# A change to a kernel

A Trainium2 kernel in raw Bass. Each change is traced through the code before it is run; then its result is given, and at the end why.

## The inputs

From the reference program:

~~~python
D_MODEL = 1024
BATCH = 1
SEQ = 512
DEPTH = 2
N_EVEN = (DEPTH + 1) // 2
N_ODD = DEPTH // 2
LRU_WIDTH = D_MODEL // 2
LRU_HEADS = 8
LRU_HEAD_DIM = LRU_WIDTH // LRU_HEADS
LRU_CONV = 4
LRU_C = 8.0
LRU_MIN_RAD = 0.9
LRU_MAX_RAD = 0.999
SC_WIDTH = D_MODEL // 2
SC_CONV = 3
EVEN_IN = 2 * LRU_WIDTH + 3 * SC_WIDTH
SGU_WIDTH = D_MODEL // 2
SGU_HEADS = 8
SGU_HEAD_DIM = SGU_WIDTH // SGU_HEADS
CHUNK = 128
FOX_HEADS = 8
FOX_HEAD_DIM = 64
FOX_WIDTH = FOX_HEADS * FOX_HEAD_DIM
Q_BLOCK = 128
ODD_IN = 2 * SGU_WIDTH + 3 * FOX_WIDTH + FOX_HEADS
D_FF = 2816
FFN_CONV = 3
EPS = 1e-6
DEPTH_2 = 1
GRID_W = 64
CTX_LEN = 256
N_MOD = 6
GDN_HEADS = 8
GDN_DK = 128
GDN_DV = 128
GDN_CONV = 5
GDN_CHUNK = 64
DT_MIN = 0.001
DT_MAX = 0.1
GDN_QKV_W = GDN_HEADS * (2 * GDN_DK + GDN_DV)
MLA_HEADS = 8
MLA_Q_LORA = 384
MLA_KV_LORA = 256
MLA_NOPE = 128
MLA_ROPE = 64
MLA_V = 128
MLA_QK = MLA_NOPE + MLA_ROPE
ROPE_THETA = 10000.0
ROPE_AXIS = MLA_ROPE // 2
ROPE_FREQS = ROPE_AXIS // 2
def setup_inputs(seed=0):
    out = dict(first_inputs(seed))
    for name, value in second_inputs(seed + 1).items():
        if name != "x":
            out[name + "_2"] = value
    return out
def setup_inputs(seed=0):
    import zlib
    import numpy as np
    out = dict(_drawn_inputs(seed))
    spreads = {}
    factors = {'lru_ba': 7.205,
     'lru_bx': 4.539,
     'sgu_norm': 5.094,
     'fox_bf': 4.632,
     'ctx_2': 3.003,
     'b_mod_2': 4.4,
     'norm_attn_2': 8.0,
     'norm_mlp_2': 27.013,
     'gdn_out_norm_2': 21.507,
     'mla_q_a_norm_2': 22.512,
     'mla_kv_a_norm_2': 28.595,
     'q_norm_2': 8.0,
     'k_norm_2': 21.948}
    for name, (base, spread) in spreads.items():
        noise = np.random.default_rng([zlib.crc32(name.encode()), seed]).standard_normal(out[name].shape)
        drawn = base * np.exp(spread * noise) if base else spread * noise
        out[name] = jnp.asarray(drawn.astype(out[name].dtype))
    for name, factor in factors.items():
        out[name] = (out[name] * factor).astype(out[name].dtype)
    return out
~~~

## The kernel

This version passes the check below. Parts that the changes do not touch are left out, as marked.

~~~python
from contextlib import ExitStack
import numpy as np
import concourse.bass as bass
from concourse import mybir
F32, F32R, BF16, U32 = mybir.dt.float32, mybir.dt.float32r, mybir.dt.bfloat16, mybir.dt.uint32
ACT = mybir.ActivationFunctionType
ALU = mybir.AluOpType
AX = mybir.AxisListType
P = 128
T = 512
TC = 256
D = 1024
KD = D // P
# ... lines 14 to 22 left out
class Signal:
    def __init__(self, sem, base):
        self.sem = sem
        self.base = base
        self.total = 0
    def up(self, amount=1):
        self.total += amount
        return self.sem
    def count(self, n):
        return n + self.base
class Chain:
    def __init__(self, nc, ctx, name):
        self.sem = ctx.enter_context(nc.semaphore(name))
        self.n, self.loop, self.j = 0, None, 0
# ... lines 37 to 42 left out
    def up(self):
        if self.loop:
            self.j += 1
        else:
            self.n += 1
        return self.sem
    def now(self):
        return self.n if not self.loop else self.loop[0] * self.loop[1] + (self.n + self.j)
class Segment:
    def __init__(self, src, n, k, tiles, cols=None):
        self.src, self.n, self.k, self.tiles = src, n, k, tiles
        self.cols = cols or tiles * P
        self.size = k * self.cols
        self.g0 = None
class Unit:
    def __init__(self, seg, u, parity, i, turns):
        self.seg, self.u, self.turns = seg, u, turns
        self.slot = (seg.g0 + parity) % 2
        self.use = (seg.g0 + parity) // 2 + i
        self.g = u + seg.g0
        self.parity, self.turn = parity, i
class Machine:
    def __init__(self, nc, ctx):
        self.nc, self.ctx = nc, ctx
        self.signals, self.idle, self.made = {}, [], 0
# ... lines 68 to 70 left out
        for name, shape, split in (("ring", [P, 3, 2, SLOT], 6 * SLOT), ("arena", [P, ARENA], SPLIT),
# ... lines 72 to 76 left out
            if name == "ring":
                self.ring = plain
# ... lines 79 to 89 left out
        self.small = sb("small", [P, 288])
        self.gcols = sb("gcols", [P, 6, 96])
        self.mods = sb("mods", [P, 48, 2])
        self.psum = ctx.enter_context(nc.psum_tensor("psum", [P, 8, 512], F32))
# ... lines 94 to 99 stand in the diff
        self.segments, self.units = [], []
    def sig(self, name):
        if name not in self.signals:
            if not self.idle:
                self.idle.append((self.ctx.enter_context(self.nc.semaphore(f"signal{self.made}")), 0))
                self.made += 1
            self.signals[name] = Signal(*self.idle.pop(0))
        return self.signals[name]
    def sem(self, name):
        return self.sig(name).sem
    def count(self, name, n):
        return self.sig(name).count(n)
    def up(self, name, amount=1):
        return self.sig(name).up(amount)
    def end_stage(self):
        self.idle += [(s.sem, s.base + s.total) for s in self.signals.values()]
        self.signals = {}
    def at(self, offset, *shape):
        n = int(np.prod(shape))
        v = self.arena[:, offset:offset + n] if offset < ARENA else self.tail[:, offset - ARENA:offset - ARENA + n]
        if len(shape) == 2:
            v = v.rearrange("p (a b) -> p a b", b=shape[1])
        if len(shape) == 3:
            v = v.rearrange("p (a b c) -> p a b c", b=shape[1], c=shape[2])
        return v
    def rounded(self, view):
        rounded = self.rounded_names[view.tensor.name]
        ap = [[rounded.shape[1], P]] + [list(x) for x in view.ap][1:]
        return bass.AP(tensor=rounded, offset=view.offset, ap=ap)
    def plan(self, segments):
        for seg in segments:
# ... lines 131 to 135 left out
    def walk(self, eng, seg, body, chain=None, per_turn=0, head=2):
        pairs = max(0, (seg.n - 2 - head) // 2)
        if pairs < 2:
            pairs = 0
# ... lines 140 to 156 left out
    def load(self, sp, seg, u, slot):
        src = seg.src[u] if isinstance(u, int) else \
            seg.src[bass.ds(u, 1), :, :].rearrange("a p f -> (a p) f")
        sp.dma_start(self.ring[:, 0, slot, 0:seg.size], src).then_inc(self.raw_full[slot], 16)
# ... lines 161 to 165 left out
    def split_hi(self, dve, seg, slot, use):
        dve.wait_ge(self.raw_full[slot], (use + 1) * 16)
        dve.tensor_copy(self.rounded(self.ring[:, 1, slot, 0:seg.size]),
                        self.ring[:, 0, slot, 0:seg.size]).then_inc(self.hi_done, 1)
    def split_lo(self, pool, seg, slot, g):
        pool.wait_ge(self.hi_done, g + 1)
        pieces = 4 if seg.size > 1024 else 2 if seg.size > 512 else 1
        for i in range(pieces):
            raw, high, low = [self.ring[:, part, slot, i * seg.size // pieces:(i + 1) * seg.size // pieces]
                              for part in range(3)]
            last = pool.tensor_tensor(self.rounded(low), raw, self.rounded(high).bitcast(F32), ALU.subtract)
        last.then_inc(self.lo_done, 1)
    def dve_unit(self, dve, unit):
        if isinstance(unit.u, int) and unit.g in self.ends:
            self.kept_hi = unit
            return
        nxt = self.ahead(unit)
        if nxt:
            self.split_hi(dve, nxt[0], unit.slot, unit.use + 1)
    def act_unit(self, act, unit):
        nxt, slot = self.ahead(unit), unit.slot
        act.wait_ge(self.raw_full[slot], (unit.use + 2) * 16)
        act.activation(self.rounded(self.ring[:, 1, slot, 0:nxt[0].size]), self.ring[:, 0, slot, 0:nxt[0].size],
                       ACT.Copy).then_inc(self.hi_done, 1)
    def dve_kept(self, dve):
        unit = self.kept_hi
# ... lines 192 to 194 left out
    def dve_unit_low(self, dve, unit):
        raw, high, low = [self.ring[:, part, unit.slot, 0:self.ahead(unit)[0].size] for part in range(3)]
        dve.wait_ge(self.hi_done, unit.g + 3)
        dve.tensor_tensor(self.rounded(low), raw, self.rounded(high).bitcast(F32), ALU.subtract).then_inc(self.lo_done, 1)
    def pool_unit(self, pool, unit):
        if isinstance(unit.u, int) and unit.g in self.ends:
# ... lines 201 to 206 left out
        unit = self.kept_lo
# ... lines 208 to 211 left out
    def product(self, pe, out, weights, moving, start, stop):
        (wh, wl), (xh, xl) = weights, moving
        r = self.rounded
        pe.matmul(out, r(wh), r(xh), start=start, stop=False)
# ... lines 216 to 235 stand in the diff
                pe.wait_ge(m.sem(self.made[0]), m.count(self.made[0], self.made[1] + k + 1))
            if between and t == 1 and k == 0:
                between()
            last = m.product(pe, m.psum[:, 2 * unit.slot + t, :], self.weights(unit, k, t),
                             self.halves(k), k == 0, k == seg.k - 1)
            if k == seg.k - 1:
                last.then_inc(m.up("done", unit.turns), 1)
def split_in_place(m, dve, hi, lo, ready, times=1):
    dve.tensor_copy(m.rounded(hi), lo).then_inc(m.vchain.up(), 1)
    dve.wait_ge(m.vchain.sem, m.vchain.now())
    dve.tensor_tensor(m.rounded(lo), lo, m.rounded(hi).bitcast(F32), ALU.subtract).then_inc(ready.up(times), 1)
def rstd_pe_sums(m, pe, acc, cols, bank, sig="ssq"):
    for i in range(cols):
        last = pe.matmul(m.psum[:, bank, i:i + 1], acc[:, i * P:(i + 1) * P], m.ones[:, 0:1],
                         start=True, stop=True)
    last.then_inc(m.up(sig), 1)
def rstd_dve_mean(m, dve, psum, mean, scale, eps=EPS):
    dve.tensor_scalar(mean, psum, scale, eps, ALU.mult, ALU.add).then_inc(m.up("mean"), 1)
def rstd_pool(m, pool, mean, half, out, count, quiet=True):
# ... lines 255 to 273 left out
def norm_stage_parts(m, acc, gain, xh, xl, shift=None, known=None, kept=True):
# ... lines 275 to 318 left out
ACC_AT = ARENA + TAIL - T
# ... lines 320 to 325 left out
class Residual:
    def __init__(self, m, seg, tile0, done0, freed0, squares, sq_at=None, scale=None, gained=None, norm=None):
        self.norm = norm
        self.m, self.seg, self.done0, self.freed0 = m, seg, done0, freed0
        self.gained = gained
        if gained:
            self.acc2, self.sq2 = m.at(gained[1], T), m.at(gained[2], 2, T)
        self.squares, self.scale = squares, scale
        self.acc = m.at(ACC_AT, T)
        self.sq = m.at(sq_at, 2, T) if squares else None
    def tile(self, unit, t):
        return unit.u * self.seg.tiles + t
    def dve_normed_unit(self, dve, unit, between=None):
# ... lines 339 to 349 left out
            dve.wait_ge(m.sem("done"), m.count("done", self.done0 + tile + 1))
# ... lines 351 to 375 left out
        dve.wait_ge(m.sem("done"), m.count("done", self.done0 + (tile + 1)))
# ... lines 377 to 390 left out
    def dve_unit(self, dve, unit):
        if self.norm and self.seg.tiles == 1:
            self.dve_single_unit(dve, unit)
            return
        if self.norm:
            self.dve_normed_unit(dve, unit)
            return
        m, tiles = self.m, self.seg.tiles
        dve.wait_ge(m.sem("done"), m.count("done", self.done0 + (unit.u + 1) * tiles))
        m.dve_unit(dve, unit)
        for t in range(tiles):
            tile = self.tile(unit, t)
            h = pick(m.h, tile)
            bank = m.psum[:, 2 * unit.slot + t, :]
            if self.scale is None:
                ins = dve.tensor_tensor(h, bank, h, ALU.add)
            else:
                ins = dve.scalar_tensor_tensor(h, bank, col(self.scale, tile), h, ALU.mult, ALU.add)
            ins.then_inc(m.up("freed", unit.turns), 1)
            if self.squares and not (isinstance(tile, int) and tile < 2):
                self.add_square(dve, tile - 1, unit, t)
# ... lines 412 to 427 left out
    def act_unit(self, act, unit):
# ... lines 429 to 437 left out
        for t in range(self.seg.tiles):
# ... lines 439 to 442 left out
            first, slot = isinstance(tile, int) and tile == 0, self.slot_of(tile, unit, t)
# ... lines 444 to 467 left out
RB_AT = SCAN_AT
class RawNorm:
    def __init__(self, m, acc, gain, xh, xl, first=0, row_at=RB_AT, tag="x"):
        self.m, self.acc, self.gain, self.xh, self.xl = m, acc, gain, xh, xl
        self.first, self.high, self.ready = first, tag + "high", tag + "ready"
        self.mean, self.root = m.small[:, S_MEAN:S_MEAN + NT], m.small[:, S_ROOT:S_ROOT + NT]
        self.tmp, self.half = m.small[:, S_TMP:S_TMP + NT], m.small[:, S_HALF:S_HALF + NT]
        self.rb = m.at(row_at, T)
# ... lines 476 to 505 left out
class Modulation:
    def __init__(self, m, src, cond_src, layer):
        self.m, self.src, self.cond_src, self.layer = m, src, cond_src, layer
        self.cond = m.at(COND_AT, 2, D)
        self.sums = m.mods[:, :, :].rearrange("p a b -> p (a b)")
# ... lines 511 to 523 left out
    def sp_unit(self, sp, unit, half, up):
# ... lines 525 to 528 left out
        src = self.src[tile] if isinstance(tile, int) else self.src[bass.ds(tile, 1), :, :].rearrange("a p f -> (a p) f")
        sp.dma_start(buffer, src).then_inc(m.up(loaded, 16 * unit.turns), 16)
    def dve_unit(self, dve, unit, half, up):
        self.dve_first(dve, unit, half, up)
        self.dve_second(dve, unit, half, up)
# ... lines 534 to 551 left out
def ffn_stage(m, segs, gain, taps, mod, gained=None, then=None):
    xh, xl = m.at(0, KD, T), m.at(4096, KD, T)
# ... lines 554 to 556 left out
    acc, sq = m.at(ACC_AT, T), tmp[:, 1, :, :]
    norm = RawNorm(m, acc, gain, xh, xl, first=HELD, row_at=ROW_AT)
    up = [Dense(m, s, lambda k: (xh[:, k, :], xl[:, k, :])) for s in (segs[0], segs[2])]
# ... lines 560 to 591 left out
                    pe.wait_ge(m.sem("normsummed"), m.count("normsummed", KD - HELD))
# ... lines 593 to 642 left out
                        act.wait_ge(m.sem("done"), m.count("done", f0 + unit.u * 2 + 2))
# ... lines 644 to 648 left out
                act.wait_ge(m.sem("gated"), m.count("gated", before + 1))
# ... lines 650 to 653 left out
    def dve(dve):
# ... lines 655 to 658 left out
            dve.wait_ge(m.sem("normsquare"), m.count("normsquare", k + 1 - HELD))
            if k > HELD:
                dve.wait_ge(m.sem("normsummed"), m.count("normsummed", k - HELD))
            dve.tensor_tensor(acc, acc, sq[:, k - HELD, :], ALU.add).then_inc(m.up("normsummed"), 1)
# ... lines 663 to 665 left out
        for half in range(2):
            f0 = half * per_half
            def up_unit(unit):
# ... lines 669 to 672 left out
                    dve.wait_ge(m.sem("done"), m.count("done", f0 + unit.u * 2 + (t + 1)))
# ... lines 674 to 684 left out
                def low():
# ... lines 686 to 715 left out
        for seg in segs:
            m.walk(pool, seg, lambda unit: m.pool_unit(pool, unit))
    run_stage(m, dict(sp=sp, pe=pe, act=act, dve=dve, pool=pool))
# ... lines 719 to 724 left out
    run_stage(m, dict(sp=sp, pe=nop, dve=nop, pool=nop))
# ... lines 726 to 729 left out
def softplus_exp(m, act, mag, y, count=1):
    act.wait_ge(m.sem("magnitude"), m.count("magnitude", count))
    act.activation(y, mag, ACT.Exp, scale=-1.0).then_inc(m.up("decayed"), 1)
def softplus_sum(m, dve, x, y, z, acc, out, count=1, between=None):
# ... lines 734 to 743 left out
    dve.tensor_scalar(acc, y, 1.0 / 17, None, ALU.mult).then_inc(c.up(), 1)
# ... lines 745 to 747 left out
    for k in range(7, 0, -1):
        dve.scalar_tensor_tensor(acc, acc, 1.0 / (2 * k + 1), y, ALU.add, ALU.mult).then_inc(c.up(), 1)
        dve.wait_ge(c.sem, c.now())
    dve.scalar_tensor_tensor(acc, acc, 1.0, z, ALU.add, ALU.mult).then_inc(c.up(), 1)
    dve.wait_ge(c.sem, c.now())
    dve.tensor_scalar(acc, acc, 2.0, None, ALU.mult).then_inc(c.up(), 1)
    dve.wait_ge(c.sem, c.now())
    dve.scalar_tensor_tensor(out, x, 0.0, acc, ALU.max, ALU.add).then_inc(c.up(), 1)
    dve.wait_ge(c.sem, c.now())
GATES_AT = 20480 + 4 * T
def lru_stage(m, seg_in, seg_out, v, gates_w, x, vectors, first, then):
    xh, xl = m.at(0, KD, T), m.at(4096, KD, T)
# ... lines 760 to 763 left out
    sp8 = m.small[:, 24:28]
    s = [m.small[:, 28 + 4 * i:32 + 4 * i] for i in range(5)]
# ... lines 766 to 782 stand in the diff
        for view, src in then:
            sp.dma_start(view, src).then_inc(m.up("constantsin", 16), 16)
        m.walk(sp, seg_in, lambda unit: m.sp_unit(sp, unit))
# ... lines 786 to 791 stand in the diff
        m.walk(pool, seg_in, lambda unit: m.pool_unit(pool, unit))
        m.walk(pool, seg_out, lambda unit: m.pool_unit(pool, unit))
    def units(seg):
        return [Unit(seg, u, u % 2, u // 2, 1) for u in range(seg.n)]
    def pe(pe):
# ... lines 797 to 806 left out
        for unit in units(seg_in):
# ... lines 808 to 810 left out
            if unit.u == 0:
                pe.wait_ge(m.sem("unitsin"), m.count("unitsin", 16 * len(first)))
                pe.wait_ge(m.sem("normsummed"), m.count("normsummed", KD - 1))
# ... lines 814 to 817 left out
        for unit in units(seg_out):
# ... lines 819 to 821 left out
    def act(act):
        act.wait_ge(m.sem("halves"), m.count("halves", 1))
        act.activation(m.small[:, 287:288], m.small[:, S_HALF:S_HALF + 1], ACT.Square).then_inc(m.achain.up(), 1)
        act.wait_ge(m.sem("vectorsin"), m.count("vectorsin", 16))
        for k in range(KD):
            act.wait_ge(m.sem(f"xin{k // 2}"), m.count(f"xin{k // 2}", 16))
            norm.act_high(act, k)
            if k >= 3:
                act.wait_ge(m.sem("normsummed"), m.count("normsummed", k - 2))
            act.activation(acc if k == 0 else sq[:, k % 2, :], m.h[:, k, :], ACT.Square).then_inc(m.up("normsquare"), 1)
# ... lines 832 to 873 left out
        for unit in units(seg_out):
            res.act_unit(act, unit)
# ... lines 876 to 893 stand in the diff
        us = units(seg_in)
        def begin(unit):
            dve.wait_ge(m.sem("done"), m.count("done", 2 * unit.u + 2))
            m.dve_unit(dve, unit)
        def scaled(unit, t, out):
            dve.tensor_tensor(out, bank(unit, t), rb, ALU.mult).then_inc(m.up("freed"), 1)
        def gate_a(unit):
            begin(unit)
# ... lines 902 to 955 left out
        begin(us[0])
# ... lines 957 to 962 left out
        begin(us[1])
# ... lines 964 to 967 left out
        gate_v(us[5]), variance(2), variance(3), conv_b(1)
# ... lines 969 to 977 stand in the diff
        for unit in units(seg_out):
            res.dve_unit(dve, unit)
        res.dve_end(dve)
    run_stage(m, dict(sp=sp, pe=pe, act=act, dve=dve, pool=pool))
# ... lines 982 to 985 left out
HEADS, HD = 8, 64
def unrolled(seg):
    return [Unit(seg, u, u % 2, u // 2, 1) for u in range(seg.n)]
def pe_token_unit(m, pe, unit, halves, tiles=NT, between=None):
    pe.wait_ge(m.lo_done, unit.g + 1)
# ... lines 991 to 1003 left out
def odd_in_stage(m, seg_f, seg_in, v, loads):
    xh, xl = m.at(0, KD, T), m.at(4096, KD, T)
# ... lines 1006 to 1013 left out
    halves = lambda k: (xh[:, k, :], xl[:, k, :])
    din, dfg = Dense(m, seg_in, halves), Dense(m, seg_f, halves)
# ... lines 1016 to 1018 left out
    def sp(sp):
        for view, src in loads:
            sp.dma_start(view, src).then_inc(m.up("loaded", 16), 16)
        for unit in us:
# ... lines 1023 to 1028 left out
                    pe.wait_ge(m.sem("normsummed"), m.count("normsummed", 1))
# ... lines 1030 to 1033 left out
        for n, unit in enumerate(us):
# ... lines 1035 to 1046 left out
    def act(act):
        act.activation(gsq[:, 0, :], m.h[:, KD - 1, :], ACT.Square).then_inc(m.up("normsquare"), 1)
        norm.act_high(act, KD - 1)
        def weights(n):
            act.wait_ge(m.sem("done"), m.count("done", ends(n)))
            act.wait_ge(m.hi_done, us[n].g + 2)
            m.act_unit(act, us[n])
# ... lines 1054 to 1059 left out
                act.wait_ge(m.sem("done"), m.count("done", ends(n - 1) + t + 1))
# ... lines 1061 to 1082 left out
    def dve(dve):
        c = m.vchain
        def begin(n):
            dve.wait_ge(m.sem("done"), m.count("done", ends(n)))
# ... lines 1087 to 1130 left out
        acc = m.at(ACC_AT, T)
        dve.wait_ge(m.sem("normsquare"), m.count("normsquare", 1))
        dve.tensor_tensor(acc, acc, gsq[:, 0, :], ALU.add).then_inc(m.up("normsummed"), 1)
# ... lines 1134 to 1155 left out
            dve.wait_ge(m.sem("done"), m.count("done", ends(9) + t + 1))
# ... lines 1157 to 1160 left out
        for n, unit in enumerate(us):
# ... lines 1162 to 1169 left out
                pool.wait_ge(m.sem("halves"), m.count("halves", 1))
# ... lines 1171 to 1176 left out
    run_stage(m, dict(sp=sp, pe=pe, act=act, dve=dve, pool=pool))
# ... lines 1178 to 1181 left out
    for part, x in enumerate((q, k_)):
# ... lines 1183 to 1186 left out
    for part in range(2):
# ... lines 1188 to 1192 left out
def fox_stage(m, v):
# ... lines 1194 to 1205 left out
    pairs = HEADS // 2
# ... lines 1207 to 1209 left out
    def pe(pe):
        def scores(i):
# ... lines 1212 to 1217 left out
            if b == 0 and h >= 2:
                pe.wait_ge(m.sem("headrows"), m.count("headrows", 2 * (h - 1)))
                pe.wait_ge(m.sem("decrows"), m.count("decrows", 2 * (h - 1)))
# ... lines 1221 to 1232 left out
        def values(s):
            j, b = steps[s]
            pe.wait_ge(m.sem("ptcopied"), m.count("ptcopied", 2 * s + 2))
            if b == 0 and j:
                pe.wait_ge(m.sem("mixread"), m.count("mixread", j))
            for c in range(b + 1):
                for p in range(2):
                    h, o = 2 * j + p, HD * p
                    last = pe.matmul(m.psum[o:o + HD, value_bank(j), b * P:(b + 1) * P],
                                     vt[:, c, h * HD:(h + 1) * HD], pt[:, (2 * s + p) % PTS, c, :],
                                     start=c == 0, stop=c == b)
            last.then_inc(m.up("valued"), 1)
        def mix(j):
            if j:
                pe.wait_ge(m.sem("attended"), m.count("attended", j))
            for c in range(NT):
                for h in (2 * j, 2 * j + 1):
                    o = HD * (h % 2)
# ... lines 1251 to 1265 stand in the diff
            act.wait_ge(m.sem("maxed"), m.count("maxed", i + 1))
            if i >= PRS:
# ... lines 1268 to 1277 left out
        def mix_high(j):
            act.wait_ge(m.sem("gated"), m.count("gated", j + 1))
            act.activation(m.rounded(yh[:, j, :]), yl[:, j, :], ACT.Copy).then_inc(m.up("mixhigh"), 1)
# ... lines 1281 to 1295 stand in the diff
            b = items[i][1]
            dve.wait_ge(m.sem("scored"), m.count("scored", i + 1))
# ... lines 1298 to 1306 left out
        def mixes(j):
            dve.wait_ge(m.sem("mixed"), m.count("mixed", j + 1))
            dve.scalar_tensor_tensor(yl[:, j, :].rearrange("p (a b) -> p a b", b=P),
                                     m.psum[:, mix_bank(j), :].rearrange("p (a b) -> p a b", b=P), col(v["sgu_norm"], j),
                                     bias[:, j:j + 1, :].broadcast_to([P, NT, P]), ALU.mult, ALU.add).then_inc(
                                         m.up("mixread"), 1)
        def head_low(j):
# ... lines 1314 to 1353 stand in the diff
def add_bias(m, dve, v, tiles):
    b = v["b_mod"][:, tiles].rearrange("p (a b) -> p a b", b=1).broadcast_to([P, tiles.stop - tiles.start, 2])
    dve.tensor_tensor(m.mods[:, tiles, :], m.mods[:, tiles, :], b, ALU.add).then_inc(m.vchain.up(), 1)
    dve.wait_ge(m.vchain.sem, m.vchain.now())
def odd_out_stage(m, seg, v, ctx):
    yh, yl = m.at(Y_AT, KD, T), m.at(Y_AT + 4096, KD, T)
    dense = Dense(m, seg, lambda k: (yh[:, k, :], yl[:, k, :]))
# ... lines 1361 to 1363 left out
    xc, acc, sq = m.at(CTX_AT, KD, TC), m.at(8192 + 2 * T, TC), m.at(8192 + 2 * T + TC, 2, TC)
    n = TC // P
    mean, root, tmp, half = [m.small[:, a:a + n] for a in (S_MEAN, S_ROOT, S_TMP, S_HALF)]
    gain = m.small[:, 248:256]
    def sp(sp):
        sp.dma_start(xc, ctx.rearrange("(k p) t -> p k t", p=P)).then_inc(m.up("ctxin", 16), 16)
        for unit in us:
            m.sp_unit(sp, unit)
    def pe(pe):
        for unit in us:
# ... lines 1374 to 1383 left out
    def act(act):
        act.wait_ge(m.sem("ctxin"), m.count("ctxin", 16))
        for k in range(KD):
            if k >= 3:
                act.wait_ge(m.sem("csummed"), m.count("csummed", k - 2))
            act.activation(acc if k == 0 else sq[:, k % 2, :], xc[:, k, :], ACT.Square).then_inc(m.up("csquare"), 1)
        for unit in us[:2]:
# ... lines 1391 to 1394 left out
        for unit in us[2:]:
# ... lines 1396 to 1414 left out
        for unit in us[2:]:
# ... lines 1416 to 1420 left out
        for unit in us:
            m.pool_unit(pool, unit)
    run_stage(m, dict(sp=sp, pe=pe, act=act, dve=dve, pool=pool))
TA = T + TC
NA = TA // P
XN_AT = 18432
O_AT = 24576
CTX = slice(T, TA)
# ... lines 1429 to 1444 left out
class TokenTiles:
    def __init__(self, m, group):
        own = [O_AT + GH * T * group + GH * P * i for i in range(4)]
        tail = [S_AT + GH * P * i for i in range(7)]
        self.m = m
        self.decays = [m.at(VT_AT + GH * P * d, GH, P) for d in range(2)]
        self.k_at = tail[0:4] + own[0:2]
        self.v_at = tail[4:7] + [17408] + own[2:4]
# ... lines 1453 to 1463 left out
class FirstStep:
    def __init__(self, m, group):
        self.m, self.group = m, group
        self.e = TokenTiles(m, group).decays
        self.kt = m.at(KT_AT, GH, TA)
# ... lines 1469 to 1492 left out
def pe_wide_unit(m, pe, unit, halves, wide, ready=False):
# ... lines 1494 to 1506 left out
        for cols, out in ((slice(0, T), m.psum[:, 2 * unit.slot + t, :]),
                          (CTX, m.psum[:, 4 + unit.slot, t * TC:(t + 1) * TC])):
# ... lines 1509 to 1517 left out
class SecondNorm:
    def __init__(self, m, v, xh, xl, banks, sums_bank):
        self.m, self.v, self.xh, self.xl = m, v, xh, xl
        self.sums, (self.b12, self.b1) = sums_bank, banks
        self.xn, self.xc = m.at(XN_AT, KD, TA), m.at(CTX_AT, KD, TC)
        self.r1row = m.at(R1_AT, T)
        n = NT
        self.mean, self.r1, self.tmp, self.half = [m.small[:, a:a + n] for a in (S_MEAN, S_ROOT, S_TMP, S_HALF)]
        self.mean2, self.r12, self.r2 = m.small[:, 24:24 + n], m.small[:, 28:28 + n], m.small[:, ROOT2]
        self.gain = m.small[:, 240:248]
    def pe_sums(self, pe):
        m = self.m
        for j, acc in enumerate((m.at(ACC_AT, T), m.at(ACC2_AT, T))):
# ... lines 1531 to 1560 left out
    def dve(self, dve):
# ... lines 1562 to 1567 left out
        def low(k):
# ... lines 1569 to 1609 left out
def gdn_in_stage(m, seg, seg_bd, v, group, gc_rows):
    xh, xl = m.at(0, KD, TA), m.at(KD * TA, KD, TA)
# ... lines 1612 to 1619 left out
    halves = lambda k: (xh[:, k, :], xl[:, k, :])
    spans = lambda part: [slice(0, T)] + ([CTX] if part else [])
    cols = lambda i: m.gcols[:, i, :]
# ... lines 1623 to 1680 left out
        first = us[0]
# ... lines 1682 to 1714 left out
        for unit in us[1:]:
# ... lines 1716 to 1759 left out
            act.wait_ge(m.sem("done"), m.count("done", 2 * unit.u + (2 if part else t + 1)))
# ... lines 1761 to 1775 left out
        for unit in us[:3]:
# ... lines 1777 to 1814 left out
        def begin(unit):
            dve.wait_ge(m.sem("done"), m.count("done", 2 * unit.u + 2))
            m.dve_unit(dve, unit)
# ... lines 1818 to 1894 left out
        for unit in us[:5]:
# ... lines 1896 to 1916 left out
        for unit in us[:4]:
# ... lines 1918 to 1932 left out
        for unit in us[4:]:
# ... lines 1934 to 1937 left out
        for unit in us:
# ... lines 1939 to 1949 left out
    run_stage(m, dict(sp=sp, pe=pe, act=act, dve=dve, pool=pool))
# ... lines 1951 to 1959 left out
        at = places[12 * d:12 * d + 12]
# ... lines 1961 to 1973 left out
    sem = lambda name, d: m.sem(f"{name}{d}")
    count = lambda name, d, n: m.count(f"{name}{d}", n)
    up = lambda name, d, amount=1: m.up(f"{name}{d}", amount)
# ... lines 1977 to 2269 left out
            pool.tensor_tensor(B[d]["KD"], tok.k(tiles[d][t]), gcols(REST, tiles[d][t], d), ALU.mult).then_inc(
                up("kdec", d), 1)
# ... lines 2272 to 2349 left out
            n, old, new = tiles[d][t], B[d]["S"][t % 2], B[d]["S"][(t + 1) % 2]
# ... lines 2351 to 2429 left out
    run_stage(m, dict(sp=sp, pe=pe, act=act, dve=dve, pool=pool))
# ... lines 2431 to 2436 left out
KV_ACC_AT, KV_SQ_AT = XN_AT + T, XN_AT + T + TA
# ... lines 2438 to 2440 left out
    def __init__(self, m, weight, spread_bank):
        self.spread_bank = spread_bank
        self.m, self.weight, self.o = m, weight, m.at(O_AT, 2 * GH, T)
        self.sq = m.at(OUT_SQ_AT, GH, T)
        self.rows = [m.at(OUT_ROW_AT + T * g, T) for g in range(2)]
        self.mean, self.root, self.tmp, self.half = [m.small[:, a:a + 2 * GH * NT] for a in (64, 96, 128, 160)]
        self.bank = lambda g: 6 + g
# ... lines 2448 to 2507 left out
def mla_in_stage(m, seg, v, loads):
# ... lines 2509 to 2576 left out
    def dve(dve):
# ... lines 2578 to 2607 left out
        def q_low(k):
            dve.wait_ge(m.sem("qnhigh"), m.count("qnhigh", k + 1))
            dve.wait_ge(m.sem("qnormed"), m.count("qnormed", k + 1))
            low = cql[:, k, :]
# ... lines 2612 to 2647 left out
class HeadParts:
    def __init__(self, m):
        at = lambda o, n: [m.at(12288 + 2816 * p + o, n) for p in range(2)]
        self.knh, self.krh, self.krl, self.qnh = at(0, TA), at(TA, TA), at(2 * TA, TA), at(3 * TA, T)
        self.qrs = m.at(31744, 2, T)
ROPED, OTHER = slice(0, ROPE), slice(ROPE, 2 * ROPE)
def mla_heads_stage(m, segs, v, k_rows):
# ... lines 2655 to 2674 left out
    turned_row = m.at(TURNED_AT, P)[0:8 * NA, :]
# ... lines 2676 to 2776 left out
    def act(act):
# ... lines 2778 to 2801 left out
        act.activation(krow[:, CTX], m.psum[:, 7, 0:TC], ACT.Copy).then_inc(m.up("krowed"), 1)
# ... lines 2803 to 2809 left out
        act.wait_ge(m.sem("krscaled"), m.count("krscaled", 1))
        act.activation(m.rounded(parts.krh[0]), parts.krl[0], ACT.Copy).then_inc(m.up("krhigh"), 1)
        act.wait_ge(m.sem("done"), m.count("done", 2 * 12 + 2))
        act.wait_ge(m.hi_done, us[12].g + 2)
        m.act_unit(act, us[12])
    def dve(dve):
# ... lines 2816 to 2820 left out
        def root_newton():
# ... lines 2822 to 2826 left out
            dve.tensor_scalar(root[:, 0:8 * NT], root[:, 0:8 * NT], float(QK_N + ROPE) ** -0.5, None,
# ... lines 2828 to 2833 stand in the diff
            last.then_inc(m.up("kscaled"), 1)
            for cols, r in row:
                last = dve.tensor_tensor(parts.krl[0][:, cols], kr[:, cols], r, ALU.mult)
            last.then_inc(m.up("krscaled"), 1)
            dve.wait_ge(m.sem("qrhigh"), m.count("qrhigh", 1))
# ... lines 2839 to 2845 stand in the diff
            for cols, b in ((slice(0, T), 4), (CTX, 5)):
                o = ckl[:, k, cols]
# ... lines 2848 to 2852 left out
        def kv_low(k):
            dve.wait_ge(m.sem("kvhigh"), m.count("kvhigh", k + 1))
            dve.wait_ge(m.sem("kvnormed"), m.count("kvnormed", k + 1))
            low = ckl[:, k, :]
            dve.tensor_tensor(m.rounded(low), low, m.rounded(ckh[:, k, :]).bitcast(F32), ALU.subtract).then_inc(
# ... lines 2858 to 2939 left out
    def sp(sp):
        for unit in us:
            m.sp_unit(sp, unit)
# ... lines 2943 to 2948 stand in the diff
        pool.wait_ge(m.sem("kvmean"), m.count("kvmean", 1))
# ... lines 2950 to 2952 left out
        for name, whole, high in (("qhigh", qn[:, 0, :], parts.qnh[0]), ("khigh", ka[:, 0, :], parts.knh[0]),
                                  ("krhigh", parts.krl[0], parts.krh[0])):
            pool.wait_ge(m.sem(name), m.count(name, 1))
            for i in range(0, whole.shape[1], TC):
                x, y = whole[:, i:i + TC], high[:, i:i + TC]
                last = pool.tensor_tensor(m.rounded(x), x, m.rounded(y).bitcast(F32), ALU.subtract)
            last.then_inc(m.up("firstlow"), 1)
        m.pool_unit(pool, us[13])
    run_stage(m, dict(sp=sp, pe=pe, act=act, dve=dve, pool=pool))
# ... lines 2962 to 2967 stand in the diff
def mla_attend_stage(m, k_rows, value_unit):
# ... lines 2969 to 2974 left out
    root = m.small[:, 24 + 80:24 + 160]
    negmax, total = m.small[:, 184:216], m.small[:, 216:248]
# ... lines 2977 to 2979 left out
    scale = lambda i: col(root, 8 * steps[i][1] + steps[i][0])
# ... lines 2981 to 2990 stand in the diff
        def scores(i):
            h, b = steps[i]
            p, qs = h % 2, slice(b * P, (b + 1) * P)
# ... lines 2994 to 3000 left out
            for cols, bank in ((slice(0, T), 2 * (i % 2)), (CTX, 2 * (i % 2) + 1)):
# ... lines 3002 to 3016 left out
        def values(i):
            h, b = steps[i]
            pe.wait_ge(m.sem("ptcopied"), m.count("ptcopied", i + 1))
            if b == 0 and h >= 2:
                pe.wait_ge(m.sem("attended"), m.count("attended", h - 1))
            for j in range(NA):
                last = pe.matmul(m.psum[:, 6 + h % 2, b * P:(b + 1) * P], va[:, j, h * P:(h + 1) * P],
                                 pt[i % 2][:, j, :], start=j == 0, stop=j == NA - 1)
            last.then_inc(m.up("valued"), 1)
# ... lines 3026 to 3032 left out
    def act(act):
# ... lines 3034 to 3044 left out
        def turned_keys(h):
            act.wait_ge(m.sem("krscaled"), m.count("krscaled", h))
# ... lines 3047 to 3066 left out
                    turned_keys(h + 1)
# ... lines 3068 to 3081 stand in the diff
            dve.wait_ge(m.sem("qrhigh"), m.count("qrhigh", h))
            high = r(qrs[:, h % 2, :])
            dve.tensor_tensor(high[other(h), :], qr[turned(h), h // 2, :], high[turned(h), :].bitcast(F32),
                              ALU.subtract).then_inc(m.up("qrlow"), 1)
# ... lines 3086 to 3112 left out
    def pool(pool):
        def low(name, whole, high, h, ready):
            pool.wait_ge(m.sem(name), m.count(name, h))
            size = whole.shape[1]
# ... lines 3117 to 3119 left out
            last.then_inc(m.up(ready), 1)
# ... lines 3121 to 3130 left out
RAW_H_AT, RAW_L_AT, CONST_AT = 8192 + 8 * T, 16384 + 8 * T, 31744
def merge_stage(m, segs, v, seg_up):
# ... lines 3133 to 3155 left out
    def pe(pe):
        npe(pe)
        freed, gated = m.sig("freed"), m.sig("gated")
# ... lines 3159 to 3208 left out
    def dve(dve):
# ... lines 3210 to 3255 left out
        first = unrolled(seg_up)
# ... lines 3257 to 3262 left out
def mlp_stage(m, segs, v):
# ... lines 3264 to 3269 left out
    acc, sq, csum = m.at(ACC_AT, T), ah[:, 4:6, :], m.at(CONST_AT, 4, P)
# ... lines 3271 to 3354 left out
        def weights(unit):
            act.wait_ge(m.sem("done"), m.count("done", 2 * unit.u + 2))
            act.wait_ge(m.hi_done, unit.g + 2)
            m.act_unit(act, unit)
# ... lines 3359 to 3669 left out
~~~

## The check

Each version is built for the chip and then run in the instruction-level simulator with its race detector on. The run must end, and the outputs must be finite and agree with the reference within bounds. A version can fail by a data race, a semaphore race, a deadlock, NaN or inf, wrong values, a read of memory that it has not written, or a refusal by the build. The simulator fills memory that was never written with NaN and refuses most reads of bytes that still belong to an earlier tile. The race detector takes semaphore waits and drains, with what follows from them, as order. Queue order serves between TensorE's matmuls and transposes, except in the row-tile case below; on another engine it does not order a compute instruction's write after an earlier compute instruction's read, whatever the distance. It also counts as data races, when nothing orders them, two engines on one PSUM bank and 32-partition quadrant, reads included; two matmuls from different row tiles of one tiling mode into one bank and quadrant; and two Pool instructions in which different Q7 cores both read or both write the same 16 partitions, the cores being counted from each operand's start partition. A wait on an engine's compute instruction covers its earlier compute instructions. Most reads of SBUF or PSUM bytes last written under another tensor's name are refused, padding included.

## Change 1, to the kernel above

~~~diff
--- before.py
+++ after.py
@@ -94,6 +94,7 @@
         self.raw_full = [ctx.enter_context(nc.semaphore(f"raw_full{s}")) for s in range(2)]
         self.hi_done = ctx.enter_context(nc.semaphore("hi_done"))
         self.lo_done = ctx.enter_context(nc.semaphore("lo_done"))
+        self.second_row = ctx.enter_context(nc.semaphore("second_row"))
         self.vchain = Chain(nc, ctx, "vector_order")
         self.achain = Chain(nc, ctx, "scalar_order")
         self.gchain = Chain(nc, ctx, "gpsimd_order")
@@ -216,20 +217,24 @@
         pe.matmul(out, r(wh), r(xl), start=False, stop=False)
         return pe.matmul(out, r(wl), r(xh), start=False, stop=stop)
 class Dense:
-    def __init__(self, m, seg, halves, ready=False, made=None):
+    def __init__(self, m, seg, halves, ready=False, made=None, pieces=0):
         self.m, self.seg, self.halves, self.ready = m, seg, halves, ready
-        self.made = made
+        self.made, self.pieces = made, pieces
     def weights(self, unit, k, t):
         o = k * self.seg.cols + t * P
         return [self.m.ring[:, part, unit.slot, o:o + P] for part in (1, 2)]
     def pe_unit(self, pe, unit, between=None):
         m, seg = self.m, self.seg
-        pe.wait_ge(m.lo_done, unit.g + 1)
         first = isinstance(unit.u, int) and unit.u == 0
+        pieces = self.pieces if first else 0
+        if not pieces:
+            pe.wait_ge(m.lo_done, unit.g + 1)
         order = [(t, k) for t in range(seg.tiles) for k in range(seg.k)]
         if first and self.ready:
             order.sort(key=lambda tk: tk[1])
         for t, k in order:
+            if pieces and t == 0 and k % (seg.k // pieces) == 0:
+                pe.wait_ge(m.sem("wlow"), m.count("wlow", k // (seg.k // pieces) + 1))
             if first and self.ready and t == 0:
                 pe.wait_ge(m.sem("xready"), m.count("xready", k + 1))
             if first and self.made and t == 0:
@@ -766,17 +771,20 @@
     acc, sq = m.at(ACC_AT, T), m.at(16384, 2, T)
     norm = RawNorm(m, acc, v["mix0_norm"], xh, xl)
     rb, rb2, xs = norm.rb, m.at(RB_AT + T, T), m.at(RB_AT + 2 * T, 2, T)
-    din = Dense(m, seg_in, lambda k: (xh[:, k, :], xl[:, k, :]), True)
+    PIECES = 4
+    piece = lambda i: slice(i * seg_in.size // PIECES, (i + 1) * seg_in.size // PIECES)
+    din = Dense(m, seg_in, lambda k: (xh[:, k, :], xl[:, k, :]), True, pieces=PIECES)
     dout = Dense(m, seg_out, lambda k: (yh[:, k, :], yl[:, k, :]), made=("yready", 0))
     res = Residual(m, seg_out, 0, 20, 20, True, sq_at=8192,
                    norm=RawNorm(m, acc, v["ffn_norm0"], m.at(0, KD, T), m.at(4096, KD, T), tag="next"))
     bank = lambda unit, t: m.psum[:, 2 * unit.slot + t, :]
     def sp(sp):
-        m.load(sp, *m.units[0], 0)
-        for i in range(4):
-            sp.dma_start(m.h[:, 2 * i:2 * i + 2, :], x[:, 2 * i:2 * i + 2, :]).then_inc(m.up(f"xin{i}", 16), 16)
+        for i in range(PIECES):
+            landed = m.raw_full[0] if i == PIECES - 1 else m.up(f"win{i}", 16)
+            sp.dma_start(m.ring[:, 0, 0, piece(i)], seg_in.src[0][:, piece(i)]).then_inc(landed, 16)
             if i == 0:
                 sp.dma_start(vectors[0], vectors[1]).then_inc(m.up("vectorsin", 16), 16)
+            sp.dma_start(m.h[:, 2 * i:2 * i + 2, :], x[:, 2 * i:2 * i + 2, :]).then_inc(m.up(f"xin{i}", 16), 16)
         for view, src in first:
             sp.dma_start(view, src).then_inc(m.up("unitsin", 16), 16)
         m.load(sp, *m.units[1], 1)
@@ -786,6 +794,10 @@
         m.walk(sp, seg_out, lambda unit: m.sp_unit(sp, unit))
         sp.wait_ge(m.sem("constantsin"), m.count("constantsin", 16 * len(then)))
     def pool(pool):
+        for k in range(1, KD):
+            pool.wait_ge(m.sem("normsquare"), m.count("normsquare", k + 1))
+            pool.wait_ge(m.sem("normsummed"), m.count("normsummed", k - 1))
+            pool.tensor_tensor(acc, acc, sq[:, k % 2, :], ALU.add).then_inc(m.up("normsummed"), 1)
         pool.wait_ge(m.lo_done, 1)
         m.split_lo(pool, m.units[1][0], 1, 1)
         norm.pool_root(pool)
@@ -876,18 +888,27 @@
     def dve(dve):
         c = m.vchain
         dve.memset(m.small[:, S_HALF:S_HALF + 6], -0.5).then_inc(m.up("halves"), 1)
-        m.split_hi(dve, m.units[0][0], 0, 0)
-        dve.wait_ge(m.hi_done, 1)
-        raw, high, low = [m.ring[:, i, 0, 0:m.units[0][0].size] for i in range(3)]
-        dve.tensor_tensor(m.rounded(low), raw, m.rounded(high).bitcast(F32), ALU.subtract).then_inc(m.lo_done, 1)
+        def weights(i):
+            if i == PIECES - 1:
+                dve.wait_ge(m.raw_full[0], 16)
+            else:
+                dve.wait_ge(m.sem(f"win{i}"), m.count(f"win{i}", 16))
+            raw, high, low = [m.ring[:, part, 0, piece(i)] for part in range(3)]
+            made = m.hi_done if i == PIECES - 1 else c.up()
+            dve.tensor_copy(m.rounded(high), raw).then_inc(made, 1)
+            if i == PIECES - 1:
+                dve.wait_ge(m.hi_done, 1)
+            else:
+                dve.wait_ge(c.sem, c.now())
+            dve.tensor_tensor(m.rounded(low), raw, m.rounded(high).bitcast(F32), ALU.subtract).then_inc(m.up("wlow"), 1)
         for k in range(KD):
+            if k % 2 == 0:
+                weights(k // 2)
             norm.dve_low(dve, k)
             if k == KD - 2:
+                dve.wait_ge(m.sem("wlow"), m.count("wlow", PIECES))
+                dve.memset(m.small[:, 286:287], 0.0).then_inc(m.lo_done, 1)
                 m.split_hi(dve, m.units[1][0], 1, 0)
-            if k:
-                dve.wait_ge(m.sem("normsquare"), m.count("normsquare", k + 1))
-                dve.wait_ge(m.sem("normsummed"), m.count("normsummed", k - 1))
-                dve.tensor_tensor(acc, acc, sq[:, k % 2, :], ALU.add).then_inc(m.up("normsummed"), 1)
         dve.tensor_scalar(s[0], v["lru_lambda"], -1.0, None, ALU.mult).then_inc(c.up(), 1)
         dve.wait_ge(c.sem, c.now())
         softplus_abs(m, dve, s[0], s[1])
@@ -969,9 +990,14 @@
         gate_v(us[6]), recur(2), conv_b(2)
         gate_v(us[7]), recur(3), conv_b(3)
         for unit in us[8:]:
-            begin(unit)
+            if unit.u == 8:
+                begin(unit)
             for t in range(2):
                 j = 2 * (unit.u - 8) + t
+                if unit.u == 9:
+                    dve.wait_ge(m.sem("done"), m.count("done", 2 * unit.u + t + 1))
+                    if t == 1:
+                        m.dve_unit(dve, unit)
                 dve.tensor_tensor(yl[:, 4 + j, :], bank(unit, t), bv[:, j, :], ALU.mult).then_inc(m.up("freed"), 1)
                 dve.wait_ge(m.sem("freed"), m.count("freed", 16 + j + 1))
                 split_in_place(m, dve, yh[:, 4 + j, :], yl[:, 4 + j, :], m.sig("yready"))
@@ -1251,15 +1277,15 @@
                     last = pe.matmul(m.psum[o:o + HD, mix_bank(j), c * P:(c + 1) * P],
                                      g_[:, c, h * HD:(h + 1) * HD], w[:, h, :], start=True, stop=True)
             last.then_inc(m.up("mixed"), 1)
-        for i in range(n + 5):
+        for i in range(n + 6):
             if i < n:
                 scores(i)
-            if i % 8 == 6 and i < n:
-                mix(i // 8)
+            if i % 8 == 1 and i >= 9:
+                mix(i // 8 - 1)
             if 4 <= i < n + 4:
                 turn(i - 4)
-            if i >= 6 and i % 2 == 0:
-                values(i // 2 - 3)
+            if i >= 7 and i % 2:
+                values((i - 7) // 2)
     def act(act):
         def exponent(i):
             width = P * (items[i][1] + 1)
@@ -1281,15 +1307,16 @@
         def head_high(j):
             act.wait_ge(m.sem("valued"), m.count("valued", NT * (j + 1)))
             act.activation(m.rounded(yh[:, 4 + j, :]), m.psum[:, value_bank(j), :], ACT.Copy).then_inc(m.up("headhigh"), 1)
-        for i in range(n + 6):
+        mix_at = {min(8 * j + 15, n + 4): j for j in range(pairs)}
+        for i in range(n + 7):
             if i < n:
                 exponent(i)
             if 4 <= i < n + 4:
                 turned(i - 4)
-            if i >= 9 and (i - 9) % 8 == 0:
-                mix_high((i - 9) // 8)
-            if i >= 13 and (i - 13) % 8 == 0:
-                head_high((i - 13) // 8)
+            if i in mix_at:
+                mix_high(mix_at[i])
+            if i >= 14 and (i - 14) % 8 == 0:
+                head_high((i - 14) // 8)
     def dve(dve):
         c = m.vchain
         def maxes(i):
@@ -1314,40 +1341,40 @@
             dve.wait_ge(m.sem("headhigh"), m.count("headhigh", j + 1))
             dve.tensor_tensor(m.rounded(yl[:, 4 + j, :]), m.psum[:, value_bank(j), :],
                               m.rounded(yh[:, 4 + j, :]).bitcast(F32), ALU.subtract).then_inc(m.up("attended"), 1)
-        for i in range(n + 6):
+        for i in range(n + 7):
             if i < n:
                 maxes(i)
             if 2 <= i <= n + 1:
                 norms(i - 2)
-            if i % 8 == 7 and i < n:
-                mixes(i // 8)
-            if i >= 13 and (i - 13) % 8 == 0:
-                head_low((i - 13) // 8)
+            if i % 8 == 2 and i >= 10:
+                mixes(i // 8 - 1)
+            if i >= 14 and (i - 14) % 8 == 0:
+                head_low((i - 14) // 8)
     def pool(pool):
         def pair_rows(j):
             if j >= 2:
                 pool.wait_ge(m.sem("scored"), m.count("scored", 8 * (j - 1)))
-                pool.wait_ge(m.sem("gated"), m.count("gated", j - 1))
+                if j >= 3:
+                    pool.wait_ge(m.sem("mixlow"), m.count("mixlow", j - 2))
             for h in (2 * j, 2 * j + 1):
                 fox_head_rows(m, pool, q, k_, h)
                 fox_rows(m, pool, v, cums, h)
         def gated(j):
             t = yl[:, j, :]
             pool.wait_ge(m.sem("mixread"), m.count("mixread", j + 1))
-            pool.wait_ge(m.sem("decrows"), m.count("decrows", 4 * min(j + 1, pairs - 1)))
+            pool.wait_ge(m.sem("decrows"), m.count("decrows", 4 * min(j + 2, pairs - 1)))
             pool.tensor_tensor(t, t, u_[:, j, :], ALU.mult).then_inc(m.up("gated"), 1)
         def mix_low(j):
             t = yl[:, j, :]
             pool.wait_ge(m.sem("mixhigh"), m.count("mixhigh", j + 1))
             pool.wait_ge(m.sem("gated"), m.count("gated", j + 1))
-            pool.wait_ge(m.sem("decrows"), m.count("decrows", 4 * min(j + 2, pairs - 1)))
             pool.tensor_tensor(m.rounded(t), t, m.rounded(yh[:, j, :]).bitcast(F32), ALU.subtract).then_inc(
                 m.up("mixlow"), 1)
         pair_rows(1)
         for j in range(pairs):
-            gated(j)
             if j + 2 < pairs:
                 pair_rows(j + 2)
+            gated(j)
             mix_low(j)
     run_stage(m, dict(sp=lambda e: None, pe=pe, act=act, dve=dve, pool=pool))
 CTX_AT, MODS_READY = SCAN_AT, 16
@@ -2828,6 +2855,7 @@
                               ALU.mult).then_inc(c.up(), 1)
         def first_keys():
             dve.wait_ge(m.sem("rootrows"), m.count("rootrows", 1))
+            dve.tensor_copy(turned_row, m.psum[0:8 * NA, 7, 0:P]).then_inc(m.up("rowsout"), 1)
             row = ((slice(0, T), m.psum[:, 6, :]), (CTX, m.psum[:, 7, TC:T]))
             for cols, r in row:
                 last = dve.tensor_tensor(ka[:, 0, cols], ka[:, 0, cols], r, ALU.mult)
@@ -2839,7 +2867,6 @@
             high = m.rounded(parts.qrs[:, 0, :])
             dve.tensor_tensor(high[OTHER, :], qr[ROPED, 0, :], high[ROPED, :].bitcast(F32),
                               ALU.subtract).then_inc(m.up("qrlow"), 1)
-            dve.tensor_copy(turned_row, m.psum[0:8 * NA, 7, 0:P]).then_inc(m.up("rowsout"), 1)
         def kv_normed(k):
             if k == 0:
                 dve.wait_ge(m.sem("spread"), m.count("spread", 1))
@@ -2943,6 +2970,8 @@
         sp.wait_ge(m.sem("rowsout"), m.count("rowsout", 1))
         sp.dma_start(k_rows, turned_row).then_inc(m.up("rowstored", 16), 16)
         sp.wait_ge(m.sem("rowstored"), m.count("rowstored", 16))
+        for part, source in zip(second_key_row(m), key_row_source(k_rows, 1)):
+            sp.dma_start(part, source).then_inc(m.second_row, 16)
     def pool(pool):
         m.pool_kept(pool)
         m.pool_unit(pool, us[0])
@@ -2962,6 +2991,8 @@
 TURNED_AT = 32512
 def key_row(m, h):
     return m.at(17920, T), m.at(35072, TC)
+def second_key_row(m):
+    return m.at(30208, T), m.at(35072, TC)
 def key_row_source(k_rows, h):
     return [bass.AP(tensor=k_rows.tensor, offset=(8 * a + h) * P, ap=[[0, P], [8 * P, n], [1, P]])
             for a, n in ((0, NT), (NT, NA - NT))]
@@ -2981,10 +3012,10 @@
     r = m.rounded
     turned = lambda h: slice(ROPE * (h % 2), ROPE * (h % 2) + ROPE)
     other = lambda h: turned(h + 1)
+    key_rows = lambda h: key_row(m, h) if h > 1 else second_key_row(m)
     def sp(sp):
-        for h in range(1, 8):
-            if h >= 2:
-                sp.wait_ge(m.sem("krscaled"), m.count("krscaled", h - 1))
+        for h in range(2, 8):
+            sp.wait_ge(m.sem("krscaled"), m.count("krscaled", h - 1))
             for i, part in enumerate(key_row(m, h)):
                 sp.dma_start(part, key_row_source(k_rows, h)[i]).then_inc(m.up("rowin", 16), 16)
     def pe(pe):
@@ -3068,14 +3099,17 @@
     def dve(dve):
         c = m.vchain
         def keys(h):
-            dve.wait_ge(m.sem("rowin"), m.count("rowin", 32 * h))
-            for cols, row in zip((slice(0, T), CTX), key_row(m, h)):
+            if h == 1:
+                dve.wait_ge(m.second_row, 32)
+            else:
+                dve.wait_ge(m.sem("rowin"), m.count("rowin", 32 * (h - 1)))
+            for cols, row in zip((slice(0, T), CTX), key_rows(h)):
                 last = dve.tensor_tensor(ka[:, h, cols], ka[:, h, cols], row, ALU.mult)
             last.then_inc(m.up("kscaled"), 1)
         def turned_keys(h):
             if h >= 2:
                 dve.wait_ge(m.sem("scored"), m.count("scored", NT * (h - 1)))
-            for cols, row in zip((slice(0, T), CTX), key_row(m, h)):
+            for cols, row in zip((slice(0, T), CTX), key_rows(h)):
                 last = dve.tensor_tensor(krl[h % 2][:, cols], kr[:, cols], row, ALU.mult)
             last.then_inc(m.up("krscaled"), 1)
         def turned_queries(h):
~~~

### Trace

1. The hunks in order.
 - Machine: new semaphore `second_row`.
 - `Dense`: `pieces` replaces the `lo_done` wait of unit 0 with `wlow` waits.
 - `lru_stage` setup and sp: unit 0's weights arrive in four DMAs (`win0..2`, then `raw_full[0]`), interleaved with x.
 - lru pool: takes over the sum of squares (`acc`, `sq`, `normsummed`).
 - lru dve: splits the weights by piece, a memset of `small[:, 286:287]` raises `lo_done`, and the summing is removed.
 - lru dve end: unit 9 waits on `done` per tile.
 - fox pe, act, dve: `mix`, `values`, `mixes`, `mix_high`, `head_high` and `head_low` move later.
 - fox pool: `pair_rows` goes before `gated`, with other `decrows` and `mixlow` waits.
 - MLA heads: `turned_row` is copied earlier, and sp prefetches head 1's row into 30208 and 35072.
 - MLA attend: sp starts at h = 2, and `rowin` counts shift by one head.

2. Do the weight pieces tile the unit? D is 1024, so k = 8, and two tiles give cols 256 and size 2048. A piece is 512 columns, which is two k blocks. PE's order is sorted by k, so (t,k) runs (0,0),(1,0),(0,1). At t = 0, k = 0,2,4,6 it waits `wlow` 1,2,3,4. For k = 7, t = 1, it has already waited 4. Each `wlow` comes from the low subtract, which itself waited for the high copy, so both halves are ready.

3. Is each raw piece landed before the DVE reads it? Pieces 0 to 2 wait `win{i}` 16, each with one DMA on it. Piece 3 waits `raw_full[0]` 16, which only its own DMA has raised. The Trainium skill's DMA page says that two DMAs in flight sharing a semaphore can satisfy a partial count. Here each piece has its own, so that closes. The next use of slot 0 waits 32, with the total per use still 16.

4. `hi_done` and `lo_done`: only piece 3 raises `hi_done`, to 1, at k = 6. DVE then waits `wlow` 4, and the memset raises `lo_done` to 1. Next, `split_hi` of unit 1 raises `hi_done` to 2. Pool waits `lo_done` 1, then `hi_done` 2, and makes `lo_done` 2. PE unit 1 waits `lo_done` 2. Counts agree with g + 1, and no increment is early.

5. Does the memset at column 286 hit a live value? ACT writes 287, and `S_HALF:S_HALF + 6` holds the halves. The offset of `S_HALF` is on a left-out line. The printed slices (24 to 48, 64 to 192, 184 to 256) stop below 286. Nothing printed reads 286.

6. The moved sum. For k = 1 Pool waits `normsquare` 2 and `normsummed` 0, and adds `sq[1]` to the `acc` that ACT wrote at k = 0. For k = 2 it waits 3 and 1, so its own earlier write is finished. For k = 7 it waits 8 and 6. The total is 7 = KD-1, which PE waits for. ACT refills `sq[:, k % 2]` at k = 3 after `normsummed` 1, the add that read `sq[1]`. All operands are SBUF, legal for Pool. Can Pool stall unit 1's low split for ever? It needs ACT's eight squares, whose printed waits are `xin`, `vectorsin`, `halves` and `normsummed`; none needs unit 1. This closes.

7. Does the DVE lose an order with the removed waits? It no longer sees `normsummed` directly. The scale row and mean still come through PE's sums, and PE waits `normsummed` 7. The writes in lines 902 to 955 are left out; nothing printed touches `sq` before then.

8. Unit 9. `done` counts two tiles per unit: t = 0 waits 19, t = 1 waits 20. Only unit 0 is sorted by k, so tile 0 finishes before tile 1 starts. Unit 9 is in slot 1: DVE reads bank 2 while PE writes bank 3, so there is no collision. `dve_unit` overwrites the high ring of slot 1 only after `done` 20, when PE no longer reads it. PE's seg_out unit 0 is in slot 0, prepared by unit 8, so it does not need the delayed split. No cycle.

9. Fox loop ends. There are 32 items and 16 value steps. `values` runs at i = 7, 9, …, 37, giving s = 0…15, and `range(38)` includes 37. `mix` runs at 9, 17, 25, 33. `mixes` runs at 10, 18, 26, 34. `mix_high` runs at 15, 23, 31, 36 (39 clipped). Head copies run at 14, 22, 30, 38, with `range(39)`. Every call occurs once.

10. Fox banks and deadlock. `mix(1)` at PE 17 waits `attended` 1, from DVE 14, which needs `valued` 4, issued at PE 13. `values(4)` at PE 15 waits `mixread` 1, from DVE 10 after `mix(0)` at PE 9. For the last pair, `mix(3)` at 33 waits `attended` 3 from DVE 30, and `values(12)` at 31 waits `mixread` 3 from DVE 26. Each producer lies earlier. A later `values` delays reuse of `pt`: `PTS` is on a left-out line. With 4 slots, `turned(4)` at ACT 8 follows `values(0)` at PE 7. The `valued` and `ptcopied` semaphores are still the guards.

11. Pool order is now rows(1), rows(2), gated(0), low(0), rows(3), gated(1), low(1), and so on. Is rows(2) unsafe directly after rows(1)? Its wait is `scored` 8, which protects pair 0's rows but does not prove rows(1) done. The removed `gated` wait guarded against full-width `gated`, and that no longer stands between them. The transition from head 3 to head 4 resembles 2 to 3 and 4 to 5 inside a pair, whose bodies are left out.

12. Does `gated` wait for the rows ahead of it? gated(0) waits `decrows` 8, exactly rows 1 and 2. gated(1) waits 12, all three pairs, as do the later ones. low(j) waits its own `gated`. rows(3) waits `mixlow` 1, which covers low(0). gated(1) after low(0) has rows(3) and its 12 between. gated(3) after low(2) is full width on both, so the cores coincide. rows(3) also needs `scored` 16 (PE 15), and PE wants it at 24; ACT 15 supplies `mixhigh` 1. No cycle.

13. MLA row copy. `turned_row` is now read from bank 7 right after `rootrows`. The old place added only `qrhigh`, an ACT event, and `first_keys` already reads bank 7 under the same wait. PE's lines are left out; nothing shows a later producer. It writes 32512 to 32640, inside `qrs` slot 1 (32256 to 32768), while this stage's printed code uses slot 0. Sp waits `rowstored` before any later use.

14. Prefetch. The DRAM row store is waited at 16 before the two loads, so read after write is ordered. Both loads add to `second_row`, and `keys(1)` waits the full 32. Destinations are 30208 to 30720 and 35072 to 35328. They miss `HeadParts` (12288 to 17920), `qrs`, and the turned row. Other occupants in that stage are left out.

15. Attend counts. h = 2 waits `krscaled` 1, so both readers of 35072 for h = 1 are done. `keys(2)` waits `rowin` 32 and `keys(7)` waits 192, with six heads of 32 issued. Loads for h = 3 follow `krscaled` 2, itself after `rowin` 32, so no mixing of counts.

16. No fault follows from the printed lines. The riskiest access is the prefetch into 30208 and 35072 while the heads stage runs: the `rowstored` wait closes its source, and `second_row` 32 its reader. Next is rows(2) behind rows(1). The forecast is a pass, with the remaining doubt in the left-out layouts.

Verdict before the run: it passes the check (chance of passing: 73 in 100).

### Result

The version passed the check. It also gave the right result on a Trainium2 chip.

## Why change 1 passed

A near version failed with a data race:

~~~text
RaceCondition: Single-core race (core 0)
WRITE(ring_rounded) without proper synchronization with prior op READ(ring_rounded) which is PE instruction #474, but this WRITE is only synchronized with PE instructions through #472.
Prior Instruction I-627 :  PE Matmult out=[dt.float32@psum_set+1536:[[4096, 128], [1, 512]]] in=[dt.float32r@arena_rounded_set+4096:[[24576, 128], [1, 512]], dt.float32r@ring_rounded_set+6272:[[12288, 128], [1, 128]]] start_tensor_calc=False stop_tensor_calc=False tile_size=(128, 128) tile_position=(0, 0) 
[cut]
~~~

From that version to this one:

~~~diff
--- before.py
+++ after.py
@@ -997,5 +997,5 @@
                 if unit.u == 9:
                     dve.wait_ge(m.sem("done"), m.count("done", 2 * unit.u + t + 1))
-                    if t == 0:
+                    if t == 1:
                         m.dve_unit(dve, unit)
                 dve.tensor_tensor(yl[:, 4 + j, :], bank(unit, t), bv[:, j, :], ALU.mult).then_inc(m.up("freed"), 1)
~~~

The tightest place is unit 9 of `seg_in` in `lru_stage`. DVE no longer calls `begin(unit)`, which waited for both tiles. It waits `2 * unit.u + t + 1`: 19 before tile 0's result is read, 20 before tile 1's. PE takes tile 0 through all k first, so at 19 it may still be in tile 1. Reading `bank(unit, 0)`, bank 2, is then safe, as PE writes bank 3. Refilling the slot is not, since one slot holds both tiles' weights. `if t == 1:` puts `m.dve_unit(dve, unit)` behind 20, raised by tile 1's last matmul.

The near version had `if t == 0:`. Its message names PE #474 reading `ring_rounded_set+6272`: with rows of 12288, that is 4096 + 2048 + 128, the high part of slot 1, tile 1, k = 0. Its output at 1536 is bank 3. The write was ordered only through PE #472. The writer is not named; it is likely the DVE `tensor_copy` in `split_hi`.

The rule comes from the message: a compute instruction's write needs synchronization with every earlier read of those bytes by another engine. The code supplies it through `done` at 20. The other moved waits also keep their producers, as far as printed. The given version passed in the simulator and gave the right result on the chip; the near version on a chip is not run.

The trace in hindsight. The forecast was right. Step 8 decided it: waits of 19 and 20, banks 2 and 3, and "only after `done` 20, when PE no longer reads it", the very order whose lack failed the near version.



Steps 5, 7, 13 and 14 rested partly on left-out layouts or bodies, and step 10 assumed "With 4 slots". Step 11 was left half open, leaning on a resemblance between head transitions whose bodies are left out. The simulator pass settles these doubts for the checker: no reported overlap from column 286, from 30208 or 35072, or from Pool rows 1 and 2. The chip result shows only that the output was right.

To carry over. When one wait for a whole unit is split into a wait per tile, check separately the reads of each tile's result and the refill of the weight slot that all its tiles share; the refill must be ordered after PE's last read of the slot, as the last tile's count does here.
